# Second feed-forward rescheduled: residual x held in rotating SBUF slots and parked in DRAM, with a new per-chunk order for the gate/up products

A Trainium2 kernel in Tile, reviewed for correctness before it was run.

## The reference

~~~python
import math
import jax, jax.numpy as jnp
from jax import lax
import numpy as np
D_MODEL = 2048
BATCH = 1
SEQ = 256
DEPTH = 1
MIX_WIDTH = D_MODEL
ATTN_WIDTH = MIX_WIDTH // 2
CONV_WIDTH = MIX_WIDTH - ATTN_WIDTH
DIFF_HEAD_DIM = 64
DIFF_V_DIM = 2 * DIFF_HEAD_DIM
N_DIFF_HEADS = ATTN_WIDTH // DIFF_V_DIM
IN_COLS = 3 * ATTN_WIDTH + 2 * CONV_WIDTH
CONV_KERNEL = 31
D_FF = 5632
ROPE_THETA = 10000.0
Q_BLOCK = 128
RMS_EPS = 1e-6
LN_EPS = 1e-5
FFN_RESIDUAL_WEIGHT = 0.5
N_MOD = 9
POS_OFFSET_MAX = 1024
kernel_name = 'hybrid_diffattn_conformer_macaron_block'
def lambda_init(layer_idx):
    return 0.8 - 0.6 * math.exp(-0.3 * layer_idx)
def rms_norm(x, g, eps=RMS_EPS):
    xf = x.astype(jnp.float32)
    y = xf * lax.rsqrt(jnp.mean(xf * xf, axis=-1, keepdims=True) + eps)
    return (y * g.astype(jnp.float32)).astype(x.dtype)
def layer_norm(x, g, b, eps=LN_EPS):
    xf = x.astype(jnp.float32)
    mu = jnp.mean(xf, axis=-1, keepdims=True)
    var = jnp.mean(jnp.square(xf - mu), axis=-1, keepdims=True)
    y = (xf - mu) * lax.rsqrt(var + eps)
    return (y * g.astype(jnp.float32) + b.astype(jnp.float32)).astype(x.dtype)
def modulate(h, shift, scale):
    return h * (1 + scale[:, None, :]) + shift[:, None, :]
def swiglu(h, w_gu, w_down):
    gu = jnp.einsum('bsd,df->bsf', h, w_gu)
    g, u = jnp.split(gu, 2, axis=-1)
    return jnp.einsum('bsf,fd->bsd', jax.nn.silu(g) * u, w_down)
def rope_tables(positions):
    inv_freq = ROPE_THETA ** (-jnp.arange(0, DIFF_HEAD_DIM, 2, dtype=jnp.float32) / DIFF_HEAD_DIM)
    ang = positions.astype(jnp.float32)[..., None] * inv_freq
    return jnp.cos(ang), jnp.sin(ang)
def apply_rope(t, cos, sin):
    cos = cos[:, :, None, None, :]
    sin = sin[:, :, None, None, :]
    tf = t.astype(jnp.float32)
    t1, t2 = jnp.split(tf, 2, axis=-1)
    out = jnp.concatenate([t1 * cos - t2 * sin, t2 * cos + t1 * sin], axis=-1)
    return out.astype(t.dtype)
def diff_attention(q, k, v, lam):
    B, S, H, _, dk = q.shape
    dv = v.shape[-1]
    nb = S // Q_BLOCK
    scale = dk ** -0.5
    qb = q.reshape(B, nb, Q_BLOCK, H, 2, dk).transpose(1, 0, 2, 3, 4, 5)
    starts = jnp.arange(nb, dtype=jnp.int32) * Q_BLOCK
    key_idx = jnp.arange(S, dtype=jnp.int32)
    def block(args):
        qi, start = args
        s = jnp.einsum('bqhmd,bkhmd->bhmqk', qi, k).astype(jnp.float32) * scale
        q_idx = start + jnp.arange(Q_BLOCK, dtype=jnp.int32)
        causal = key_idx[None, :] <= q_idx[:, None]
        p = jax.nn.softmax(jnp.where(causal, s, -jnp.inf), axis=-1)
        a = p[:, :, 0] - lam * p[:, :, 1]
        return jnp.einsum('bhqk,bkhd->bqhd', a.astype(v.dtype), v)
    out = lax.map(block, (qb, starts))
    return out.transpose(1, 0, 2, 3, 4).reshape(B, S, H, dv)
def causal_depthwise_conv(u, w, b):
    K, C = w.shape
    y = lax.conv_general_dilated(u, w[:, None, :].astype(u.dtype), window_strides=(1,),
                                 padding=[(K - 1, 0)], dimension_numbers=('NWC', 'WIO', 'NWC'),
                                 feature_group_count=C)
    return y + b
def hybrid_mixer(h, cos, sin, w_in, q_norm, k_norm, lambda_q1, lambda_k1, lambda_q2, lambda_k2,
                 subln, conv_w, conv_b, conv_ln_g, conv_ln_b, w_out, lam_init):
    B, S, _ = h.shape
    proj = jnp.einsum('bsd,de->bse', h, w_in)
    q, k, v, conv_a, conv_g = jnp.split(
        proj, [ATTN_WIDTH, 2 * ATTN_WIDTH, 3 * ATTN_WIDTH, 3 * ATTN_WIDTH + CONV_WIDTH], axis=-1)
    q = q.reshape(B, S, N_DIFF_HEADS, 2, DIFF_HEAD_DIM)
    k = k.reshape(B, S, N_DIFF_HEADS, 2, DIFF_HEAD_DIM)
    v = v.reshape(B, S, N_DIFF_HEADS, DIFF_V_DIM)
    q = apply_rope(rms_norm(q, q_norm), cos, sin)
    k = apply_rope(rms_norm(k, k_norm), cos, sin)
    lam = (jnp.exp(jnp.sum(lambda_q1.astype(jnp.float32) * lambda_k1.astype(jnp.float32)))
           - jnp.exp(jnp.sum(lambda_q2.astype(jnp.float32) * lambda_k2.astype(jnp.float32)))
           + lam_init)
    attn = diff_attention(q, k, v, lam)
    attn = (rms_norm(attn, subln) * (1.0 - lam_init)).reshape(B, S, ATTN_WIDTH)
    u = conv_a * jax.nn.sigmoid(conv_g)
    u = causal_depthwise_conv(u, conv_w, conv_b)
    u = jax.nn.silu(layer_norm(u, conv_ln_g, conv_ln_b))
    merged = jnp.concatenate([attn, u], axis=-1)
    return jnp.einsum('bse,ed->bsd', merged, w_out)
def setup_inputs(seed: int = 0) -> dict:
    key = jax.random.key(seed)
    ks = jax.random.split(key, 32)
    f32 = jnp.float32
    D, F, L = D_MODEL, D_FF, DEPTH
    def nrm(k, shape, s):
        return jax.random.normal(k, shape, f32) * s
    gate_offset = jnp.repeat(jnp.tile(jnp.array([0.0, 0.0, 1.0], f32), 3), D)
    positions = (jnp.arange(SEQ, dtype=jnp.int32)[None, :]
                 + jax.random.randint(ks[2], (BATCH, 1), 0, POS_OFFSET_MAX, dtype=jnp.int32))
    return {
        'x': nrm(ks[0], (BATCH, SEQ, D), 1.0),
        'c': nrm(ks[1], (BATCH, D), 1.0),
        'positions': positions,
        'w_ada': nrm(ks[3], (L, D, N_MOD * D), 0.1 * D ** -0.5),
        'b_ada': nrm(ks[4], (L, N_MOD * D), 0.02) + gate_offset,
        'ffn1_norm': 1.0 + nrm(ks[5], (L, D), 0.02),
        'ffn1_w_gu': nrm(ks[6], (L, D, 2 * F), D ** -0.5),
        'ffn1_w_down': nrm(ks[7], (L, F, D), F ** -0.5),
        'mix_norm': 1.0 + nrm(ks[8], (L, D), 0.02),
        'w_in': nrm(ks[9], (L, D, IN_COLS), D ** -0.5),
        'q_norm': 1.0 + nrm(ks[10], (L, DIFF_HEAD_DIM), 0.02),
        'k_norm': 1.0 + nrm(ks[11], (L, DIFF_HEAD_DIM), 0.02),
        'lambda_q1': nrm(ks[12], (L, DIFF_HEAD_DIM), 0.1),
        'lambda_k1': nrm(ks[13], (L, DIFF_HEAD_DIM), 0.1),
        'lambda_q2': nrm(ks[14], (L, DIFF_HEAD_DIM), 0.1),
        'lambda_k2': nrm(ks[15], (L, DIFF_HEAD_DIM), 0.1),
        'subln': 1.0 + nrm(ks[16], (L, DIFF_V_DIM), 0.02),
        'conv_w': nrm(ks[17], (L, CONV_KERNEL, CONV_WIDTH), CONV_KERNEL ** -0.5),
        'conv_b': nrm(ks[18], (L, CONV_WIDTH), 0.02),
        'conv_ln_g': 1.0 + nrm(ks[19], (L, CONV_WIDTH), 0.02),
        'conv_ln_b': nrm(ks[20], (L, CONV_WIDTH), 0.02),
        'w_out': nrm(ks[21], (L, MIX_WIDTH, D), MIX_WIDTH ** -0.5),
        'ffn2_norm': 1.0 + nrm(ks[22], (L, D), 0.02),
        'ffn2_w_gu': nrm(ks[23], (L, D, 2 * F), D ** -0.5),
        'ffn2_w_down': nrm(ks[24], (L, F, D), F ** -0.5),
    }
def reference(x, c, positions, w_ada, b_ada, ffn1_norm, ffn1_w_gu, ffn1_w_down, mix_norm, w_in,
              q_norm, k_norm, lambda_q1, lambda_k1, lambda_q2, lambda_k2, subln, conv_w, conv_b,
              conv_ln_g, conv_ln_b, w_out, ffn2_norm, ffn2_w_gu, ffn2_w_down):
    cos, sin = rope_tables(positions)
    c_act = jax.nn.silu(c)
    for l in range(DEPTH):
        ada = jnp.einsum('bd,de->be', c_act, w_ada[l]) + b_ada[l]
        sh1, sc1, g1, shm, scm, gm, sh2, sc2, g2 = jnp.split(ada, N_MOD, axis=-1)
        h = modulate(rms_norm(x, ffn1_norm[l]), sh1, sc1)
        x = x + FFN_RESIDUAL_WEIGHT * g1[:, None, :] * swiglu(h, ffn1_w_gu[l], ffn1_w_down[l])
        h = modulate(rms_norm(x, mix_norm[l]), shm, scm)
        y = hybrid_mixer(h, cos, sin, w_in[l], q_norm[l], k_norm[l], lambda_q1[l], lambda_k1[l],
                         lambda_q2[l], lambda_k2[l], subln[l], conv_w[l], conv_b[l],
                         conv_ln_g[l], conv_ln_b[l], w_out[l], lambda_init(l))
        x = x + gm[:, None, :] * y
        h = modulate(rms_norm(x, ffn2_norm[l]), sh2, sc2)
        x = x + FFN_RESIDUAL_WEIGHT * g2[:, None, :] * swiglu(h, ffn2_w_gu[l], ffn2_w_down[l])
    return x
_drawn_inputs = setup_inputs
def setup_inputs(seed=0):
    import zlib
    import numpy as np
    out = dict(_drawn_inputs(seed))
    spreads = {}
    factors = {'ffn1_norm': 5.569,
     'mix_norm': 3.45,
     'q_norm': 6.116,
     'k_norm': 6.576,
     'lambda_q2': 200.0,
     'subln': 155.055,
     'conv_b': 14.206,
     'conv_ln_g': 179.092,
     'conv_ln_b': 186.564,
     'ffn2_norm': 29.802,
     'lambda_q1': 3.284}
    for name, (base, spread) in spreads.items():
        noise = np.random.default_rng([zlib.crc32(name.encode()), seed]).standard_normal(out[name].shape)
        drawn = base * np.exp(spread * noise) if base else spread * noise
        out[name] = __import__('jax').numpy.asarray(drawn.astype(out[name].dtype))
    for name, factor in factors.items():
        out[name] = (out[name] * factor).astype(out[name].dtype)
    return out
~~~

## The kernel before

This version passed the check below.

Parts that the change does not touch are left out, as marked.

~~~python
from collections import deque
from contextlib import ExitStack, nullcontext
import numpy as np
import concourse.bass as bass
import concourse.tile as tile
from concourse import mybir
from concourse._compat import with_exitstack
F32 = mybir.dt.float32
F32R = mybir.dt.float32r
BF16 = mybir.dt.bfloat16
I32 = mybir.dt.int32
U16 = mybir.dt.uint16
AF = mybir.ActivationFunctionType
ALU = mybir.AluOpType
AX = mybir.AxisListType
P = 128
D = 2048
S = 256
NT = 2
KT = 16
F = 5632
NCH = 22
NFT = 44
H = 8
DH = 64
CK = 31
UNITS = 3
PRE = 3
DVE_COLS = 2
SOONER = 150
AHEAD = 3
EXT = (1,) * 8 + (2,) * 4 + (3,) * 3
LOADS = [(0,), (1,), (2, 3), (4, 5), (6, 7)] + [(c,) for c in range(8, NCH)]
BY_TILE = 5
X_BEHIND = 2
AGAIN = [4, 5, 6]
EARLY = [[3, 8, 9], [4, 5, 6], [7, 10, 11], [12, 13, 14]]
EARLY_3 = [13, 14]
DUE = ((8, 4), (16, 6), (22, 8), (57, 16), (108, 24), (151, 32))
TAPS = (6, 5, 6, 6, 6, 6, 8, 6, 6, 6)
TAPS_OUT = 12
WIDE = tuple(range(CK - 9, CK - 1))
SEVEN = (3, 5, 8, 10, 13, 15, 17)
KEPT = 6
CROSSBAR = {0: False, 96: True}
RMS_EPS = 1e-6
LN_EPS = 1e-5
LAM_INIT = 0.8 - 0.6 * float(np.exp(-0.3 * 0))
NEG = -1e30
_COLS = {}
def _cols():
    pos = 0
    for name, n in (("c", KT), ("bada", 144), ("ident", P), ("n1", 16), ("nm", 16), ("n2", 16), ("convw", 8 * CK),
                    ("convb", 8), ("lng", 8), ("lnb", 8), ("subln", 1), ("qn", DH), ("kn", DH), ("lam", 4 * DH),
                    ("inv", 32), ("mask", P)):
        _COLS[name] = (pos, n)
        pos += n
    return pos
NCOLS = _cols()
@with_exitstack
def block_kernel(ctx: ExitStack, tc: tile.TileContext, x_in, pos_in, w_ada, small, w_gu1, w_dn1,
                 w_in, w_out, w_gu2, w_dn2, out):
    nc = tc.nc
    const = ctx.enter_context(tc.tile_pool(name="const", bufs=1))
    cbp = ctx.enter_context(tc.tile_pool(name="cbp", bufs=1))
    blkp = ctx.enter_context(tc.tile_pool(name="blkp", bufs=28))
    rawp = ctx.enter_context(tc.tile_pool(name="rawp", bufs=4))
    whp = ctx.enter_context(tc.tile_pool(name="whp", bufs=4))
    wlp = ctx.enter_context(tc.tile_pool(name="wlp", bufs=4))
    tmpp = ctx.enter_context(tc.tile_pool(name="tmpp", bufs=6))
    smp = ctx.enter_context(tc.tile_pool(name="smp", bufs=8))
    dramp = ctx.enter_context(tc.tile_pool(name="dramp", bufs=1, space=bass.MemoryType.DRAM))
    accp = ctx.enter_context(tc.tile_pool(name="accp", bufs=6, space=bass.MemoryType.PSUM))
    tpp = ctx.enter_context(tc.tile_pool(name="tpp", bufs=2, space=bass.MemoryType.PSUM))
    uid = [0]
# ... lines 76 to 78 left out
    def blk(shape, dtype=F32):
        return blkp.tile(shape, dtype, tag="blk", name=nm("blk"))
    def tmp(shape, dtype=F32):
        return tmpp.tile(shape, dtype, tag="tmp", name=nm("tmp"))
    def sm(shape, tag="sm"):
        return smp.tile(shape, F32, tag=tag, name=nm(tag))
    def acc_tile(shape=(P, 512)):
        return accp.tile(list(shape), F32, tag="acc", name=nm("acc"))
    def tp_tile(shape=(P, 512)):
        return tpp.tile(list(shape), F32, tag="tp", name=nm("tp"))
    cst = const.tile([P, NCOLS], F32, name="cst")
    pos_i = const.tile([P, NT], I32, name="pos_i")
    xall = const.tile([P, NT, D], F32, name="xall")
    x = [xall[:, :, n * 512:(n + 1) * 512] for n in range(4)]
    first_cols = _COLS["nm"][0]
    nc.sync.dma_start(out=cst[:, :first_cols], in_=small[:, :first_cols])
    def load_x(t):
        return nc.sync.dma_start(out=xall[:, t, :], in_=x_in[t * P:(t + 1) * P, :])
    load_x(0)
    def col(name):
        p0, n = _COLS[name]
        return cst[:, p0:p0 + n]
    ident = col("ident")
    c_col = const.tile([P, KT], F32, name="c_col")
    identb = const.tile([P, P], BF16, name="identb")
    maskb = const.tile([P, P], BF16, name="maskb")
    half = const.tile([P, 8], F32, name="half")
    nc.gpsimd.memset(half, -0.5)
    nc.scalar.activation(out=c_col, in_=col("c"), func=AF.Silu)
    c_bc = cbp.tile([P, D], F32, tag="c_bc", name="c_bc")
    for i in range(4):
        pc = acc_tile()
        for j in range(4):
            k = 4 * i + j
            nc.tensor.transpose(pc[:, j * P:(j + 1) * P], c_col[:, k:k + 1].to_broadcast([P, P]), ident)
        nc.scalar.copy(out=c_bc[:, i * 512:(i + 1) * 512], in_=pc)
    def rstd_of(ss, n, count, eps):
        nc.vector.tensor_scalar(out=ss, in0=ss, scalar1=1.0 / count, scalar2=eps, op0=ALU.mult, op1=ALU.add)
        nc.gpsimd.tensor_tensor(out=ss, in0=ss, in1=half[:, :n], op=ALU.pow)
    bg = deque()
    def fill(n):
        while n > 0 and bg:
            units, fn = bg.popleft()
            fn()
# ... lines 123 to 128 left out
    def tick():
        for e in later:
            e[0] -= 1
        while later and later[0][0] <= 0:
            later.pop(0)[1]()
    def flush():
# ... lines 135 to 137 left out
    def ada(j):
        g = j // 8
        if g not in ada_cols:
            ada_cols[g] = const.tile([P, 8], F32, name=f"ada{g}")
        raw = rawp.tile([P, D], F32, tag="raw", name=nm("raw"))
        nc.sync.dma_start(out=raw, in_=w_ada[j])
        nc.vector.tensor_tensor_reduce(out=raw, in0=raw, in1=c_bc, scale=1.0, scalar=0.0, op0=ALU.mult,
                                       op1=ALU.add, accum_out=ada_cols[g][:, j % 8:j % 8 + 1])
# ... lines 146 to 150 left out
    credit = [0.0]
    def ada_until(j):
        while ada_next[0] < j:
            ada(ada_next[0])
            ada_next[0] += 1
    def ada_due(rows):
# ... lines 157 to 162 left out
        ada_until(j0)
    def ada_share(r, limit):
        credit[0] += r
        while credit[0] >= 1.0:
# ... lines 167 to 171 left out
    scales = const.tile([P, 3 * KT], F32, name="scales")
    def modulation(base, k, norm):
        if (base, k) not in mods and base > 0:
# ... lines 175 to 177 left out
            G = scales[:, base // 3 + k0:base // 3 + k0 + 4]
# ... lines 179 to 182 left out
        elif (base, k) not in mods:
# ... lines 184 to 186 left out
            G = scales[:, base // 3 + k:base // 3 + k + 1]
# ... lines 188 to 191 left out
    def first_modulation():
        ada_cols[0] = const.tile([P, 8], F32, name="ada0")
# ... lines 194 to 209 left out
    def gate(base, scale):
# ... lines 211 to 216 left out
        def rest():
            tp = tp_tile()
            nc.tensor.transpose(tp[:KT, :P], g, ident)
            row = tmp([KT, P])
            nc.scalar.copy(out=row, in_=tp[:KT, :P])
            line = dramp.tile([KT, P], F32, name=nm("gate_line"))
            nc.sync.dma_start(out=line, in_=row)
            for pr in range(2):
                b = blk([P, 2, 512])
                src = line[8 * pr:8 * pr + 8, :].rearrange("k p -> (k p)").partition_broadcast(P)
                nc.sync.dma_start(out=b.rearrange("p a b -> p (a b)"), in_=src)
                res.extend((b[:, 0, :], b[:, 1, :]))
        after_tiles(1, rest)
        return res
    w_dma = [None]
    def w_tile(src, held=False, ks=(0, 4), small_raw=False):
        k0, n = ks[0], ks[1] - ks[0]
        src = src.rearrange("p (k n) -> p k n", k=4)
        if not small_raw:
            raw = rawp.tile([P, 4, 512], F32, tag="raw", name=nm("raw"))
            w_dma[0] = nc.sync.dma_start(out=raw[:, :n, :], in_=src[:, k0:k0 + n, :])
        views = {}
        for h in range(0, n, 2):
            m = min(2, n - h)
            if small_raw:
                part = blk([P, 2, 512])
                w_dma[0] = nc.sync.dma_start(out=part[:, :m, :], in_=src[:, k0 + h:k0 + h + m, :])
                rw = part[:, :m, :]
            else:
                rw = raw[:, h:h + m, :]
            hi = blk([P, 2, 512], F32R) if held else whp.tile([P, 2, 512], F32R, tag="whi", name=nm("whi"))
            nc.scalar.copy(out=hi[:, :m, :], in_=rw)
            lo = blk([P, 2, 512], F32R) if held else wlp.tile([P, 2, 512], F32R, tag="wlo", name=nm("wlo"))
            nc.vector.tensor_sub(out=lo[:, :m, :], in0=rw, in1=hi[:, :m, :].bitcast(F32))
            for j in range(m):
                views[k0 + h + j] = (hi[:, j, :], lo[:, j, :])
        return lambda j: views[j]
    def w_first(cs, held):
        n = len(cs)
        raw = blk([P, 2, 512])
        w_dma[0] = nc.sync.dma_start(out=raw[:, :n, :], in_=w_gu1[cs[0]:cs[0] + n, 0].rearrange("c p n -> p c n")[:, :, :512])
        hi = blk([P, 2, 512], F32R) if held else whp.tile([P, 2, 512], F32R, tag="whi", name=nm("whi"))
        lo = blk([P, 2, 512], F32R) if held else wlp.tile([P, 2, 512], F32R, tag="wlo", name=nm("wlo"))
        def split():
            nc.scalar.copy(out=hi[:, :n, :], in_=raw[:, :n, :])
            nc.vector.tensor_sub(out=lo[:, :n, :], in0=raw[:, :n, :], in1=hi[:, :n, :].bitcast(F32))
        return [lambda j, i=i: (hi[:, i, :], lo[:, i, :]) for i in range(n)], split
    def mm3(acc, a, w, start, stop, lo_last=False):
        ah, al = a
        wh, wl = w
        nc.tensor.matmul(acc, ah, wh, start=start, stop=False)
        if lo_last:
            nc.tensor.matmul(acc, al, wh, start=False, stop=False)
            return nc.tensor.matmul(acc, ah, wl, start=False, stop=stop)
        nc.tensor.matmul(acc, ah, wl, start=False, stop=False)
        return nc.tensor.matmul(acc, al, wh, start=False, stop=stop)
    last_mm = [None]
    def behind(t):
        return tc.issue_after(last_mm[0].ins) if t else nullcontext()
    def mm_tile(accs, w, act, k0, start, stop, ts=(0, 1), ks=(0, 4)):
        for j in range(*ks):
            for t in ts:
                last_mm[0] = mm3(accs[t], act(k0 + j, t), w(j), start and j == ks[0], stop and j == ks[1] - 1)
        tick()
    def split_from_psum(tp, hi, lo):
        nc.scalar.copy(out=hi, in_=tp)
        nc.vector.tensor_sub(out=lo, in0=tp, in1=hi.bitcast(F32))
    def square_sum(n, t, dst, vec=False):
        q = tmp([P, 512])
        if vec:
            nc.vector.tensor_tensor_reduce(out=q, in0=x[n][:, t, :], in1=x[n][:, t, :], scale=1.0, scalar=0.0,
                                           op0=ALU.mult, op1=ALU.add, accum_out=dst[:, t, n:n + 1])
            return
        nc.scalar.activation(out=q, in_=x[n][:, t, :], func=AF.Square, accum_out=dst[:, t, n:n + 1])
    class Norm:
        def __init__(self, base, norm, ss_, dve_cols=2):
            self.base, self.norm, self.ss, self.dve_cols = base, norm, ss_, dve_cols
            self.r = [None] * NT
            self.hh, self.hl = [None] * 4, [None] * 4
# ... lines 296 to 302 left out
        def begin(self, kb, t, vec):
            if self.r[t] is None:
                self.rstd(t)
            if self.hh[kb] is None:
                self.hh[kb], self.hl[kb] = blk([P, 4, S], F32R), blk([P, 4, S], F32R)
            xn = tmp([P, 512])
            if vec:
# ... lines 310 to 313 left out
        def transposed(self, xn):
            tp = tp_tile((P, 4, P))
            for j in range(4):
                nc.tensor.transpose(tp[:, j, :], xn[:, j * P:(j + 1) * P], ident)
            return tp, tmp([P, 4, P])
        def tile(self, src, hf, dst):
            k, ts = dst
            G, SH = modulation(self.base, k, self.norm)
# ... lines 322 to 325 left out
        def begin_first(self):
            self.hh[0], self.hl[0] = blk([P, 4, S], F32R), blk([P, 4, S], F32R)
            tps = [tp_tile((P, 2, S)) for _ in range(2)]
            self.raws = [tps[j // 2][:, j % 2, :] for j in range(4)]
# ... lines 330 to 340 left out
        def piece(self, kb, t, fine=False):
# ... lines 342 to 345 left out
            if fine:
                tp, hf = self.transposed(xn)
                for j in range(4):
                    self.tile(tp[:, j, :], hf[:, j, :], (4 * kb + j, slice(t * P, (t + 1) * P)))
# ... lines 350 to 352 left out
        def complete(self, kb, t):
# ... lines 354 to 358 left out
            for j in range(4):
                G, SH = modulation(self.base, 4 * kb + j, self.norm)
# ... lines 361 to 366 left out
            nc.vector.tensor_sub(out=lo, in0=hf, in1=hi.bitcast(F32))
        def act(self, k, t):
            self.complete(k // 4, t)
            sl_ = (slice(None), k % 4, slice(t * P, (t + 1) * P))
            return self.hh[k // 4][sl_], self.hl[k // 4][sl_]
    HOLD = 3
    HOLD_DN = 3
    def down_strassen(w_dn, aT, a_act, gate_of, evac_last, share, pend, finish):
        order = ((0, 0), (0, 1), (1, 0), (1, 1))
        kept = {}
        in_c_bc = cbp.tile([P, 2, 2, 4, P], F32R, tag="c_bc", name="in_c_bc")
        def sums_of(c):
# ... lines 379 to 389 left out
            i = SEVEN.index(c)
            keep = i < KEPT
            if keep:
                if i < 2:
                    sp = in_c_bc[:, i]
                else:
                    sp = blk([P, 2, 4, P], F32R)
                hi, lo = sp[:, 0], sp[:, 1]
            else:
                hi, lo = tmp([P, 4, P], F32R), tmp([P, 4, P], F32R)
            nc.scalar.copy(out=hi, in_=q)
            nc.vector.tensor_sub(out=lo, in0=q, in1=hi.bitcast(F32))
            res = [(hi[:, i], lo[:, i]) for i in range(4)]
# ... lines 403 to 405 left out
        def split(src, n):
            hi = whp.tile([P, 2, 512], F32R, tag="whi", name=nm("whi"))
            lo = wlp.tile([P, 2, 512], F32R, tag="wlo", name=nm("wlo"))
            nc.scalar.copy(out=hi[:, :n, :], in_=src)
            nc.vector.tensor_sub(out=lo[:, :n, :], in0=src, in1=hi[:, :n, :].bitcast(F32))
            return [(hi[:, i, :], lo[:, i, :]) for i in range(n)]
        gbc = None
        todo = []
        plain = [acc_tile() for _ in range(4)]
        for np_ in range(2):
            seven = [None] * 4
            held = []
            def place(i, np_=np_):
                t, n = order[i][0], 2 * np_ + order[i][1]
                return t, n, x[n][:, t, :]
            def final(i, acc, place=place):
                t, n, xs = place(i)
                m = tmp([P, 512])
                nc.vector.tensor_mul(out=m, in0=acc, in1=gbc[n])
                nc.vector.tensor_add(out=xs, in0=xs, in1=m)
            def store(i, place=place):
                t, n, xs = place(i)
                nc.sync.dma_start(out=out[t * P:(t + 1) * P, n * 512:(n + 1) * 512], in_=xs)
            for c in range(NCH):
                share()
                first, last = c == 0, c == NCH - 1
                if c in SEVEN:
                    raw = rawp.tile([P, 4, 512], F32, tag="raw", name=nm("raw"))
                    nc.sync.dma_start(out=raw, in_=w_dn[np_, c].rearrange("p (k n) -> p k n", k=4))
                    s1, s2, s3, s4 = sums_of(c)
                    (b11,) = split(raw[:, 0:1, :], 1)
                    b21, b22 = split(raw[:, 2:4, :], 2)
                    nc.vector.tensor_sub(out=raw[:, 0:2, :], in0=raw[:, 1:4:2, :], in1=raw[:, 0:2, :])
                    t1, t3 = split(raw[:, 0:2, :], 2)
                    nc.vector.tensor_sub(out=raw[:, 3, :], in0=raw[:, 3, :], in1=raw[:, 0, :])
                    nc.vector.tensor_sub(out=raw[:, 2, :], in0=raw[:, 2, :], in1=raw[:, 3, :])
                    t4, t2 = split(raw[:, 2:4, :], 2)
                    go, end = c == SEVEN[0], c == SEVEN[-1]
                    if go:
                        if np_ == 0:
                            seven = [acc_tile(), acc_tile(), tp_tile(), tp_tile()]
                        else:
                            seven = [acc_tile() for _ in range(4)]
                    mm3(seven[0], a_act(2 * c, 0), b11, go, end)
                    mm3(plain[0], a_act(2 * c + 1, 0), b21, False, False)
                    mm3(plain[1], s4, b22, False, False)
                    mm3(seven[1], s1, t1, go, end)
                    mm3(seven[3], s3, t3, go, end)
                    mm3(seven[2], s2, t2, go, end)
                    mm3(plain[2], a_act(2 * c + 1, 1), t4, False, False)
                    tick()
                    if end:
                        p1, p5, p6, p7 = seven
                        u = [tmp([P, 512]) for _ in range(5)]
                        last_pair = np_ == 1
                        nc.scalar.copy(out=u[0], in_=p1)
                        nc.vector.tensor_add(out=u[4], in0=p6, in1=u[0])
                        def step_1(u=u, p5=p5):
# ... lines 464 to 475 left out
                        else:
                            todo += [step_1, step_2, step_3]
                    continue
                w = w_tile(w_dn[np_, c])
                if np_ == 1 and c >= NCH - 2:
                    held.append((c, w))
                    if todo:
                        todo.pop(0)()
                    continue
                for k in range(2):
                    for i, (t, n) in enumerate(order):
                        mm3(plain[i], a_act(2 * c + k, t), w(2 * k + n), first and k == 0, last and k == 1)
                tick()
                if first and np_ == 0:
                    while pend:
                        finish(*pend.pop(0))
                    gbc = gate_of()
                if todo:
                    todo.pop(0)()
            if np_ == 0:
                while todo:
                    todo.pop(0)()
                def done(i, acc, u, place=place):
                    t, n, xs = place(i)
                    nc.vector.tensor_add(out=u, in0=acc, in1=u)
                    nc.vector.tensor_mul(out=u, in0=u, in1=gbc[n])
                    nc.vector.tensor_add(out=xs, in0=xs, in1=u)
                    nc.sync.dma_start(out=out[t * P:(t + 1) * P, n * 512:(n + 1) * 512], in_=xs)
                todo += [lambda p=plain, u=u: (done(0, p[0], u[0]), done(1, p[1], u[1])),
                         lambda p=plain, u=u: (done(2, p[2], u[2]), done(3, p[3], u[3]))]
                plain = [acc_tile(), acc_tile(), tp_tile(), tp_tile()]
                continue
            assert not todo
            for i, (t, n) in enumerate(order):
                with tc.issue_after(last_mm[0].ins) if i else nullcontext():
                    for c, w in held:
                        for k in range(2):
                            last_mm[0] = mm3(plain[i], a_act(2 * c + k, t), w(2 * k + n), False,
                                             c == NCH - 1 and k == 1)
                if i < 3:
                    final(i, plain[i])
                    store(i)
                else:
                    evac_last(2 + n, plain[i], t, gbc[2 + n])
    def ffn(st, w_gu, w_dn, gate_base, ada_a, ada_b, nxt, again, early, early_3):
        base = st.base
        act = st.act
        rows = [0]
        def ada_a_share(n):
            rows[0] += n
            if base == 0:
                ada_due(rows[0])
            else:
                ada_share(ada_a[0] * n / 4, ada_a[1])
        parts = [None] * NCH
        last_part = [None]
        def stage_a(c, w, accs, ts, n=4):
            mm_tile(accs, w, act, 0, True, True, ts, (0, n))
            if parts[c] is None:
                parts[c] = blk([P, NT, 512])
            for t in ts:
                last_part[0] = nc.scalar.copy(out=parts[c][:, t, :], in_=accs[t])
        def pieces(after=None):
            for kb in range(1, 4 if after and not any(e < 4 for e in ext) else 3):
                if ada_next[0] >= base + 8 * kb + 8:
                    with tc.issue_after(after.ins) if after else nullcontext():
                        for t in range(NT):
                            st.piece(kb, t)
        ext = [4] * NCH
        if not st.done:
            begun = [0]
            ws = {}
            def load(i):
                cs = LOADS[i]
                if ext[cs[0]] == 1:
                    views, split = w_first(cs, X_BEHIND < i < BY_TILE)
                    ws.update(zip(cs, views))
                    if i < BY_TILE:
                        return split
                    split()
                else:
                    ws[cs[0]] = w_tile(w_gu[cs[0], 0], False, (0, ext[cs[0]]), ext[cs[0]] < 4)
            def begin_ready():
                while begun[0] < 4 and base + 2 * begun[0] + 2 <= ada_next[0]:
                    st.tile(st.raws[begun[0]], tmp([P, S]), (begun[0], slice(0, S)))
                    begun[0] += 1
            for c in range(NCH):
                ext[c] = EXT[c] if c < len(EXT) else 4
            st.begin_first()
# ... lines 565 to 577 left out
            def first(t):
                st.tile(st.raws[0][:, t * P:(t + 1) * P], tmp([P, P]), (0, slice(t * P, (t + 1) * P)))
            def products(i, t):
                for c in LOADS[i]:
                    acc = acc_tile()
                    mm3(acc, act(0, t), ws[c](0), True, True, i > 0 and t == 0)
                    if parts[c] is None:
                        parts[c] = blk([P, NT, 512])
                    last_part[0] = nc.scalar.copy(out=parts[c][:, t, :], in_=acc)
            with tc.manual_schedule(engines={mybir.EngineType.Activation, mybir.EngineType.DVE, mybir.EngineType.PE}):
                split[0]()
# ... lines 589 to 601 left out
                with tc.issue_after(last_load.ins):
                    ada_due(rows[0])
                modulation(base, 1, st.norm)
                products(4, 0)
                for i in range(BY_TILE):
# ... lines 607 to 611 left out
            for i in range(BY_TILE, len(LOADS) + AHEAD):
                if i < len(LOADS):
# ... lines 614 to 616 left out
                    with tc.issue_after(w_dma[0].ins), tc.issue_after(st.last.ins):
                        ada_a_share(ext[LOADS[i][0]] * len(LOADS[i]))
                        begin_ready()
                if i >= BY_TILE + AHEAD:
                    cs = LOADS[i - AHEAD]
                    assert begun[0] >= ext[cs[0]]
                    for c in cs:
                        stage_a(c, ws[c], [acc_tile() for _ in range(NT)], (0, 1), ext[c])
                    pieces()
        else:
            first = [(c, w_tile(w_gu[c, 0], c > 0), [acc_tile() for _ in range(NT)]) for c in range(3)]
            for t in range(NT):
                for c, w, accs in first:
                    stage_a(c, w, accs, (t,))
            with tc.issue_after(st.last.ins):
                ada_a_share(12)
            for c in range(3, NCH):
                w = w_tile(w_gu[c, 0])
                stage_a(c, w, [acc_tile() for _ in range(NT)], (0, 1))
                ada_a_share(4)
                pieces()
        def segments(c, first, last):
            left = [(0, (ext[c], 4))] if first == 0 and ext[c] < 4 else []
            return left + [(pc, (0, 4)) for pc in range(max(first, 1), last)]
        def add_part(c, accs):
            for t in range(NT):
                nc.vector.tensor_add(out=parts[c][:, t, :], in0=accs[t], in1=parts[c][:, t, :])
        start_of = [0] * NCH
        for g in again:
            n = 4 - ext[g]
            w = w_tile(w_gu[g, 0], False, (ext[g], 4))
            accs = [acc_tile() for _ in range(NT)]
            mm_tile(accs, w, act, 0, True, True, (0, 1), (ext[g], 4))
            ext[g] = 4
            add_part(g, accs)
            ada_a_share(n)
            pieces(last_part[0])
        for i_g, g in enumerate(early):
            if nxt is norm_m and i_g == 0:
                with tc.issue_after(w_dma[0].ins):
                    nc.sync.dma_start(out=cst[:, first_cols:], in_=small[:, first_cols:])
                    nc.sync.dma_start(out=pos_i, in_=pos_in)
            accs, begun_ = {}, {}
            for c in g:
                accs[c] = [acc_tile() for _ in range(NT)]
                begun_[c] = ext[c] < 4
                if ext[c] < 4:
                    w = w_tile(w_gu[c, 0], False, (ext[c], 4))
                    mm_tile(accs[c], w, act, 0, True, False, (0, 1), (ext[c], 4))
                    ada_a_share(4 - ext[c])
                    ext[c] = 4
                    pieces(last_part[0])
            for c in g:
                upto = 3 if c in early_3 else 2
                for pc in range(1, upto):
                    ada_until(base + 8 * pc + 8)
                    pieces(last_part[0])
                    w = w_tile(w_gu[c, pc])
                    mm_tile(accs[c], w, act, 4 * pc, pc == 1 and not begun_[c], pc == upto - 1)
                    ada_a_share(4)
                add_part(c, accs[c])
                start_of[c] = upto
        aT = [None] * NCH
        def finish(c, accs):
            p = parts[c]
            m = tmp([P, NT, 256]) if CROSSBAR[base] else p[:, :, 256:]
            for t in range(NT):
                nc.vector.tensor_add(out=p[:, t, :], in0=accs[t], in1=p[:, t, :])
                nc.scalar.activation(out=p[:, t, :256], in_=p[:, t, :256], func=AF.Silu)
                nc.vector.tensor_mul(out=m[:, t, :], in0=p[:, t, :256], in1=p[:, t, 256:])
            if CROSSBAR[base]:
                planes, turned = p[:, 0, :].bitcast(U16), p[:, 1, :].bitcast(U16)
                nc.scalar.copy(out=planes.rearrange("p (b f) -> p b f", b=2),
                               in_=m.rearrange("p t f -> p (t f)").bitcast(U16).rearrange("p (f b) -> p b f", b=2))
            def rest():
                if CROSSBAR[base]:
                    nc.sync.dma_start_transpose(out=turned.rearrange("p (j s) -> p j s", s=P), in_=planes)
                    after_tiles(1, joined)
                    return
                tp = tp_tile((P, 2, S))
                for t in range(NT):
                    for i in range(2):
                        nc.tensor.transpose(tp[:, i, t * P:(t + 1) * P], m[:, t, i * P:(i + 1) * P], ident)
                halves(tp)
            def joined():
                src = p[:, 0, :].rearrange("p (i t s) -> p i t s", i=2, t=NT)
                nc.scalar.copy(out=src.bitcast(U16).rearrange("p i t (s b) -> p b t i s", b=2),
                               in_=turned.rearrange("p (b t i s) -> p b t i s", b=2, t=NT, i=2))
                halves(src.rearrange("p i t s -> p i (t s)"))
            def halves(src):
                a = blk([P, 2, 2, S], F32R)
                split_from_psum(src, a[:, 0], a[:, 1])
                aT[c] = a
            after_tiles(1, rest)
        groups = [[0, 1, 2]] + [[c] for c in range(3, NCH)]
        pend = []
        for g in groups:
            accs = {c: [acc_tile() for _ in range(NT)] for c in g}
            for i, (pc, ks) in enumerate(segments(g[0], start_of[g[0]], 4)):
                ada_until(base + 8 * pc + 8)
                pieces(last_part[0])
                for c in g:
                    w = w_tile(w_gu[c, pc], False, ks)
                    mm_tile(accs[c], w, act, 4 * pc, i == 0, pc == 3, (0, 1), ks)
                    ext[c] = 4
                    if len(g) > 1:
                        ada_a_share(ks[1] - ks[0])
                        pieces(last_part[0])
                    else:
                        ada_share(ada_b[0], ada_b[1])
                    if i == 0:
                        while pend:
                            finish(*pend.pop(0))
            for c in g:
                pend.append((c, accs[c]))
# ... lines 732 to 734 left out
        gbc = None
        def evac_last(n, acc, t, g):
            for h in range(2):
                cs = slice(256 * h, 256 * h + 256)
                m = tmp([P, 256])
                nc.vector.tensor_mul(out=m, in0=acc[:, cs], in1=g[:, cs])
                nc.vector.tensor_add(out=x[n][:, t, cs], in0=x[n][:, t, cs], in1=m)
                nc.sync.dma_start(out=out[t * P:(t + 1) * P, n * 512 + 256 * h:n * 512 + 256 * h + 256],
                                  in_=x[n][:, t, cs])
        def evac(n, accs, ts=(0, 1)):
# ... lines 745 to 749 left out
        if nxt is None:
            down_strassen(w_dn, aT, a_act, lambda: gate(gate_base, 0.5), evac_last, lambda: ada_share(*ada_b),
                          pend, finish)
            return
        prev = None
        for n in range(4):
            accs = [acc_tile() for _ in range(NT)]
            held = []
            for pc in range(11):
                hold = n == 3 and pc >= 11 - HOLD_DN
                w = w_tile(w_dn[n, pc], hold and pc > 11 - HOLD_DN)
                ada_share(ada_b[0], ada_b[1])
# ... lines 762 to 787 left out
    nlam = const.tile([P, 1], F32, name="nlam")
    sl = const.tile([P, 1], F32, name="sl")
    lsum = const.tile([P, 2], F32, name="lsum")
    def attention_constants():
        nc.vector.tensor_copy(out=identb, in_=ident)
        nc.vector.tensor_copy(out=maskb, in_=col("mask"))
        pos_f = const.tile([P, NT], F32, name="pos_f")
        nc.vector.tensor_copy(out=pos_f, in_=pos_i)
        ang = const.tile([P, NT, 32], F32, name="ang")
# ... lines 797 to 822 left out
        for name, sc in (("qn", 0.125), ("kn", 1.0)):
            g = col(name)
            gc = const.tile([P, NT, DH], F32, name=f"gc_{name}")
            gs = const.tile([P, NT, DH], F32, name=f"gs_{name}")
# ... lines 827 to 896 left out
    def qk_chunk(name, g, accs):
# ... lines 898 to 917 left out
        for t in range(NT):
# ... lines 919 to 926 left out
            A = tmp([P, 8, DH])
            nc.vector.tensor_mul(out=A, in0=a3, in1=gc[:, t, :].unsqueeze(1).to_broadcast([P, 8, DH]))
            B = tmp([P, 8, DH])
# ... lines 930 to 1135 left out
    def evac_out(n, accs, ts=(0, 1)):
        for t in ts:
            m = tmp([P, 512])
            nc.vector.tensor_mul(out=m, in0=accs[t], in1=gbc[n])
            nc.vector.tensor_add(out=x[n][:, t, :], in0=x[n][:, t, :], in1=m)
            square_sum(n, t, norm2.ss)
    accs = {}
    def out_tile(n, pc, w, start, stop):
        if start:
            accs[n] = [acc_tile() for _ in range(NT)]
        mm_tile(accs[n], w, m_act, 4 * pc, start, stop)
    gbc = None
    for i, (n, pc) in enumerate([(n, pc) for pc in range(4) for n in range(3)]):
        w = w_tile(w_out[n, pc])
        if i == 0:
            fill(put_off)
            attention_step(len(probs) + len(avq))
        if i < 2:
            fill(TAPS_OUT)
        if i == 2:
            drain()
            conv_ln()
            gbc = gate(80, 1.0)
        while m_parts[pc] < NT:
            later.pop(0)[1]()
        out_tile(n, pc, w, pc == 0, pc == 3)
    flush()
    out_tile(3, 0, w_tile(w_out[3, 0]), True, False)
    held = [(pc, w_tile(w_out[3, pc], True)) for pc in range(1, 4)]
    for n in range(3):
        evac_out(n, accs[n])
    ada_until(104)
    for t in range(NT):
        with behind(t):
            for pc, w in held:
                mm_tile(accs[3], w, m_act, 4 * pc, False, pc == 3, (t,))
        evac_out(3, accs[3], (t,))
        norm2.piece(0, t, True)
    ffn(norm2, w_gu2, w_dn2, 128, (0.78, 128), (0.5, 144), None, [], [[3], [4], [5]], [])
def _f(a):
    return np.ascontiguousarray(a)
def _layout(inputs):
    g = {k: np.asarray(v) for k, v in inputs.items()}
    def cols(v, n):
        return v.reshape(n, P).T
    order = []
    for sh, sc, gt in ((0, 1, 2), (3, 4, 5), (6, 7, 8)):
        for k in range(KT):
# ... lines 1184 to 1192 left out
    conv_w = g["conv_w"][0].T.reshape(8, P, CK).transpose(1, 0, 2).reshape(P, 8 * CK)
    parts = {
        "c": cols(g["c"][0], KT), "bada": b_ada, "n1": cols(g["ffn1_norm"][0], 16), "nm": cols(g["mix_norm"][0], 16),
        "n2": cols(g["ffn2_norm"][0], 16), "convw": conv_w, "convb": cols(g["conv_b"][0], 8),
# ... lines 1197 to 1200 left out
    }
    small = np.concatenate([parts[n] for n in _COLS], axis=1)
    def tiles(w, cols_list):
        k = w.shape[0]
        w4 = w.reshape(k // 512, 4, P, -1)
        res = np.empty((len(cols_list), k // 512, P, 4, 512), w.dtype)
        for i, cl in enumerate(cols_list):
            o = 0
            for a, b in cl:
                res[i, :, :, :, o:o + b - a] = w4[..., a:b].transpose(0, 2, 1, 3)
                o += b - a
        return res.reshape(len(cols_list), k // 512, P, 2048)
    gu = [[(256 * c, 256 * c + 256), (F + 256 * c, F + 256 * c + 256)] for c in range(NCH)]
    dn = [[(512 * n, 512 * n + 512)] for n in range(4)]
    wi = [[(3072 + 256 * c, 3328 + 256 * c), (4096 + 256 * c, 4352 + 256 * c)] for c in range(4)]
# ... lines 1216 to 1225 left out
def kernel(**inputs):
# ... lines 1227 to 1230 left out
    for name, a in _layout(inputs).items():
        arrays[f"in_{name}_dram"] = a
        args.append(nc.dram_tensor(f"in_{name}_dram", a.shape, mybir.dt.from_np(a.dtype), kind="ExternalInput").ap())
    o = nc.dram_tensor("out_0_dram", (S, D), F32, kind="ExternalOutput").ap()
# ... lines 1235 to 1239 left out
~~~

## The change

The residual `x` moves from a fixed 16 KiB tile into four slots of the `blk` pool. During the second feed-forward it is copied to DRAM, so that its slots can serve other tiles until the down projection fetches it back. In that feed-forward the first fourteen chunks run one, two or three quarters of the contraction ahead, by `AHEAD_2`. The rest is finished in the mixed order `REST_2`, which spreads weight loads and modulation rows more evenly. The freed space also lets all seven Strassen operand sums be kept for the second column pair (`KEPT = 7`).

~~~diff
--- before.py
+++ after.py
@@ -40,10 +40,12 @@
 TAPS = (6, 5, 6, 6, 6, 6, 8, 6, 6, 6)
 TAPS_OUT = 12
 WIDE = tuple(range(CK - 9, CK - 1))
 SEVEN = (3, 5, 8, 10, 13, 15, 17)
-KEPT = 6
+KEPT = 7
 CROSSBAR = {0: False, 96: True}
+AHEAD_2 = (1,) * 6 + (2,) * 4 + (3,) * 4
+REST_2 = (0, 1, 14, 15, 2, 6, 10, 16, 17, 3, 7, 11, 18, 19, 4, 8, 12, 20, 21, 5, 9, 13)
 RMS_EPS = 1e-6
 LN_EPS = 1e-5
 LAM_INIT = 0.8 - 0.6 * float(np.exp(-0.3 * 0))
 NEG = -1e30
@@ -62,9 +64,9 @@
                  w_in, w_out, w_gu2, w_dn2, out):
     nc = tc.nc
     const = ctx.enter_context(tc.tile_pool(name="const", bufs=1))
     cbp = ctx.enter_context(tc.tile_pool(name="cbp", bufs=1))
-    blkp = ctx.enter_context(tc.tile_pool(name="blkp", bufs=28))
+    blkp = ctx.enter_context(tc.tile_pool(name="blkp", bufs=32))
     rawp = ctx.enter_context(tc.tile_pool(name="rawp", bufs=4))
     whp = ctx.enter_context(tc.tile_pool(name="whp", bufs=4))
     wlp = ctx.enter_context(tc.tile_pool(name="wlp", bufs=4))
     tmpp = ctx.enter_context(tc.tile_pool(name="tmpp", bufs=6))
@@ -87,14 +89,15 @@
     def tp_tile(shape=(P, 512)):
         return tpp.tile(list(shape), F32, tag="tp", name=nm("tp"))
     cst = const.tile([P, NCOLS], F32, name="cst")
     pos_i = const.tile([P, NT], I32, name="pos_i")
-    xall = const.tile([P, NT, D], F32, name="xall")
-    x = [xall[:, :, n * 512:(n + 1) * 512] for n in range(4)]
+    x = [blk([P, NT, 512]) for _ in range(4)]
     first_cols = _COLS["nm"][0]
     nc.sync.dma_start(out=cst[:, :first_cols], in_=small[:, :first_cols])
     def load_x(t):
-        return nc.sync.dma_start(out=xall[:, t, :], in_=x_in[t * P:(t + 1) * P, :])
+        for n in range(4):
+            ld = nc.sync.dma_start(out=x[n][:, t, :], in_=x_in[t * P:(t + 1) * P, n * 512:(n + 1) * 512])
+        return ld
     load_x(0)
     def col(name):
         p0, n = _COLS[name]
         return cst[:, p0:p0 + n]
@@ -260,24 +263,25 @@
         def split():
             nc.scalar.copy(out=hi[:, :n, :], in_=raw[:, :n, :])
             nc.vector.tensor_sub(out=lo[:, :n, :], in0=raw[:, :n, :], in1=hi[:, :n, :].bitcast(F32))
         return [lambda j, i=i: (hi[:, i, :], lo[:, i, :]) for i in range(n)], split
-    def mm3(acc, a, w, start, stop, lo_last=False):
+    def mm3(acc, a, w, start, stop, lo_last=False, more=False):
         ah, al = a
         wh, wl = w
-        nc.tensor.matmul(acc, ah, wh, start=start, stop=False)
+        nc.tensor.matmul(acc, ah, wh, start=start, stop=False, skip_group_check=more)
         if lo_last:
             nc.tensor.matmul(acc, al, wh, start=False, stop=False)
             return nc.tensor.matmul(acc, ah, wl, start=False, stop=stop)
-        nc.tensor.matmul(acc, ah, wl, start=False, stop=False)
-        return nc.tensor.matmul(acc, al, wh, start=False, stop=stop)
+        nc.tensor.matmul(acc, ah, wl, start=False, stop=False, skip_group_check=more)
+        return nc.tensor.matmul(acc, al, wh, start=False, stop=stop, skip_group_check=more)
     last_mm = [None]
     def behind(t):
         return tc.issue_after(last_mm[0].ins) if t else nullcontext()
     def mm_tile(accs, w, act, k0, start, stop, ts=(0, 1), ks=(0, 4)):
         for j in range(*ks):
             for t in ts:
-                last_mm[0] = mm3(accs[t], act(k0 + j, t), w(j), start and j == ks[0], stop and j == ks[1] - 1)
+                go = start[t] if isinstance(start, tuple) else start
+                last_mm[0] = mm3(accs[t], act(k0 + j, t), w(j), go and j == ks[0], stop and j == ks[1] - 1)
         tick()
     def split_from_psum(tp, hi, lo):
         nc.scalar.copy(out=hi, in_=tp)
         nc.vector.tensor_sub(out=lo, in0=tp, in1=hi.bitcast(F32))
@@ -428,8 +432,11 @@
                 nc.sync.dma_start(out=out[t * P:(t + 1) * P, n * 512:(n + 1) * 512], in_=xs)
             for c in range(NCH):
                 share()
                 first, last = c == 0, c == NCH - 1
+                if c == 16:
+                    fetch(2 * np_)
+                    fetch(2 * np_ + 1)
                 if c in SEVEN:
                     raw = rawp.tile([P, 4, 512], F32, tag="raw", name=nm("raw"))
                     nc.sync.dma_start(out=raw, in_=w_dn[np_, c].rearrange("p (k n) -> p k n", k=4))
                     s1, s2, s3, s4 = sums_of(c)
@@ -516,8 +523,15 @@
                     final(i, plain[i])
                     store(i)
                 else:
                     evac_last(2 + n, plain[i], t, gbc[2 + n])
+    xd = dramp.tile([P, 4, NT, 512], F32, name="x_kept")
+    def spill(n):
+        if n < 4:
+            nc.sync.dma_start(out=xd[:, n], in_=x[n])
+    def fetch(n):
+        x[n] = blk([P, NT, 512])
+        nc.sync.dma_start(out=x[n], in_=xd[:, n])
     def ffn(st, w_gu, w_dn, gate_base, ada_a, ada_b, nxt, again, early, early_3):
         base = st.base
         act = st.act
         rows = [0]
@@ -541,8 +555,9 @@
                     with tc.issue_after(after.ins) if after else nullcontext():
                         for t in range(NT):
                             st.piece(kb, t)
         ext = [4] * NCH
+        start_of = [0] * NCH
         if not st.done:
             begun = [0]
             ws = {}
             def load(i):
@@ -629,20 +644,30 @@
                 for c, w, accs in first:
                     stage_a(c, w, accs, (t,))
             with tc.issue_after(st.last.ins):
                 ada_a_share(12)
-            for c in range(3, NCH):
-                w = w_tile(w_gu[c, 0])
-                stage_a(c, w, [acc_tile() for _ in range(NT)], (0, 1))
-                ada_a_share(4)
-                pieces()
+            for c, n in enumerate(AHEAD_2):
+                start_of[c] = n
+                if c < 3:
+                    continue
+                accs = [acc_tile() for _ in range(NT)]
+                for pc in range(n):
+                    ada_until(base + 8 * pc + 8)
+                    pieces()
+                    w = w_tile(w_gu[c, pc])
+                    mm_tile(accs, w, act, 4 * pc, pc == 0, pc == n - 1)
+                    ada_a_share(4)
+                    pieces()
+                parts[c] = blk([P, NT, 512])
+                for t in range(NT):
+                    last_part[0] = nc.scalar.copy(out=parts[c][:, t, :], in_=accs[t])
+                spill(c - 3)
         def segments(c, first, last):
             left = [(0, (ext[c], 4))] if first == 0 and ext[c] < 4 else []
             return left + [(pc, (0, 4)) for pc in range(max(first, 1), last)]
         def add_part(c, accs):
             for t in range(NT):
                 nc.vector.tensor_add(out=parts[c][:, t, :], in0=accs[t], in1=parts[c][:, t, :])
-        start_of = [0] * NCH
         for g in again:
             n = 4 - ext[g]
             w = w_tile(w_gu[g, 0], False, (ext[g], 4))
             accs = [acc_tile() for _ in range(NT)]
@@ -676,13 +701,13 @@
                     ada_a_share(4)
                 add_part(c, accs[c])
                 start_of[c] = upto
         aT = [None] * NCH
-        def finish(c, accs):
-            p = parts[c]
+        def finish(c, accs, us=None):
+            p = parts[c] or blk([P, NT, 512])
             m = tmp([P, NT, 256]) if CROSSBAR[base] else p[:, :, 256:]
             for t in range(NT):
-                nc.vector.tensor_add(out=p[:, t, :], in0=accs[t], in1=p[:, t, :])
+                nc.vector.tensor_add(out=p[:, t, :], in0=accs[t], in1=us[t] if us else p[:, t, :])
                 nc.scalar.activation(out=p[:, t, :256], in_=p[:, t, :256], func=AF.Silu)
                 nc.vector.tensor_mul(out=m[:, t, :], in0=p[:, t, :256], in1=p[:, t, 256:])
             if CROSSBAR[base]:
                 planes, turned = p[:, 0, :].bitcast(U16), p[:, 1, :].bitcast(U16)
@@ -707,9 +732,9 @@
                 a = blk([P, 2, 2, S], F32R)
                 split_from_psum(src, a[:, 0], a[:, 1])
                 aT[c] = a
             after_tiles(1, rest)
-        groups = [[0, 1, 2]] + [[c] for c in range(3, NCH)]
+        groups = [[0, 1, 2]] + [[c] for c in range(3, NCH)] if base == 0 else [[c] for c in REST_2]
         pend = []
         for g in groups:
             accs = {c: [acc_tile() for _ in range(NT)] for c in g}
             for i, (pc, ks) in enumerate(segments(g[0], start_of[g[0]], 4)):
@@ -1157,8 +1182,10 @@
             conv_ln()
             gbc = gate(80, 1.0)
         while m_parts[pc] < NT:
             later.pop(0)[1]()
+        if pc > 1:
+            ada_share(1.0, 110)
         out_tile(n, pc, w, pc == 0, pc == 3)
     flush()
     out_tile(3, 0, w_tile(w_out[3, 0]), True, False)
     held = [(pc, w_tile(w_out[3, pc], True)) for pc in range(1, 4)]
@@ -1170,9 +1197,9 @@
             for pc, w in held:
                 mm_tile(accs[3], w, m_act, 4 * pc, False, pc == 3, (t,))
         evac_out(3, accs[3], (t,))
         norm2.piece(0, t, True)
-    ffn(norm2, w_gu2, w_dn2, 128, (0.78, 128), (0.5, 144), None, [], [[3], [4], [5]], [])
+    ffn(norm2, w_gu2, w_dn2, 128, (1.0, 128), (0.35, 144), None, [], [], [])
 def _f(a):
     return np.ascontiguousarray(a)
 def _layout(inputs):
     g = {k: np.asarray(v) for k, v in inputs.items()}
~~~

## The check

The check is the build for the chip, then a run in the instruction-level simulator with its race detector on. The run must end, and the outputs must be finite and agree with the reference within bounds. The ways it can end:

A. it passes
B. a data race: two accesses to the same memory (SBUF, PSUM or DRAM) that nothing orders, a PSUM bank conflict among them
C. a semaphore race: a wait that different increments can meet, or an increment or clear that is not ordered with a wait and can change what the wait sees
D. deadlock or hang: instructions wait on each other for ever, whether the build finds the cycle, the simulator stops, or the run times out
E. NaN or inf turns up in an output or on the way
F. wrong values: finite, but they differ from the reference by more than the check allows
G. a read of memory that was never written or still holds another tile's data, or an access out of bounds
H. the build refuses the kernel: no space, an operand or instruction that the hardware rules do not allow, or a check of the builder such as low-precision accumulation
I. the chip stops the program with an error

## The review, before the run

**Space.** `xall` took 2·2048·4 = 16 KiB per partition. Four more `blk` slots of 4 KiB take the same, so the SBUF total does not move. `load_x(0)` writes the `x` tiles first, which leaves 28 slots for the rest until `x` is spilled, as before.

**Slots in the second FFN.**
- After the `AHEAD_2` loop there are 14 `parts`, at most 8 `hh`/`hl` tiles and the not yet released `x` tiles.
- Each finished chunk swaps a part for an `aT` tile. Chunks 14 to 21 add eight, giving at most 22 + 8 = 30 plus one or two in transit.
- In the down projection: 22 `aT`, 2 gate tiles, 5 kept sums (`i` from 2 to 6) and 2 fetched `x` tiles make 31 of 32.
- No slot deadlock is visible.

**Spill and fetch.** `spill(n)` reads `x[n]` after its last update by `evac_out`. `piece(3, t)` still reads the old `x[3]` tile, whose release waits for all its readers. `fetch` rebinds `x[n]` at `c == 16`, before `done`, `final` and `evac_last`, and `place` looks up `x[n]` when called. `xd` is a Tile DRAM tile, so write then read is ordered. Safe.

**Coverage and order.** `REST_2` names all 22 chunks once. Chunk 13 comes last, and its `aT` is needed only at `c == 13` of the down projection, many ticks later. Safe.

**PSUM.** Each chunk still takes two of six `acc` banks. Every group starts with `start` on its first product. `more` stays False and no caller passes a tuple as `start`, so matmul behaviour is unchanged. Both are unused, as is `us`, which suggests that a consumer is missing.

**Least trusted place: chunks 14 to 21 in the second FFN.** The old loop `for c in range(3, NCH)` ran `stage_a` on every chunk. That computed quarter 0 and wrote `parts[c]`. The new loop is `for c, n in enumerate(AHEAD_2)`, and `AHEAD_2` has 6 + 4 + 4 = 14 entries, so it stops at c = 13. For c = 14 to 21:
- `parts[c]` is still `None` and `start_of[c]` is 0.
- `ext = [4] * NCH` is never lowered in this branch, so `segments(14, 0, 4)` has an empty `left`. It returns only `range(max(0, 1), 4)`, which is quarters 1, 2 and 3. Quarter 0 (k = 0 to 3) is never multiplied.
- The group loop still does `pend.append((c, accs[c]))`, so `finish(*pend.pop(0))` arrives with `us=None`.
- `p = parts[c] or blk([P, NT, 512])` makes a fresh tile. The next instruction is `tensor_add(out=p[:, t, :], in0=accs[t], in1=us[t] if us else p[:, t, :])`, which reads `p` before anything has written it.

The first victim is chunk 14, third in `REST_2`. It is finished during chunk 15's first segment. By then the `blk` slots have been through many tiles, so `p` gets a recycled slot whose bytes still belong to an earlier tile. The simulator refuses such a read. Were the bytes never written, they would be NaN.

With defined bytes the result would still be wrong: eight of 22 chunks lack a quarter of the contraction and have stale data added. No other line initialises `p` or supplies quarter 0. The unwritten read comes before any output comparison.

**Rest.** `ada_share(1.0, 110)` only brings modulation rows forward. The `ada_until` calls cover the rows that each quarter needs. `in_c_bc` and the sum arithmetic are untouched by `KEPT = 7`.

Chances: A 3%, B 1%, C 1%, D 4%, E 6%, F 4%, G 75%, H 5%, I 1%.

Forecast: G

## The result

The version read memory that it had not written, or went out of bounds.

~~~text
RuntimeError: Attempt to read data for sbuf tensor blk_1951_10640 (id: 1690) accessed memory that's potentially conflicting with
  - blk_1682_9163 (line 82, id: 1458)
~~~

## The repair

A later version passed the same check. Against the failing version:

~~~diff
--- before.py
+++ after.py
@@ -657,19 +657,19 @@
                     mm_tile(accs, w, act, 4 * pc, pc == 0, pc == n - 1)
                     ada_a_share(4)
                     pieces()
                 parts[c] = blk([P, NT, 512])
                 for t in range(NT):
                     last_part[0] = nc.scalar.copy(out=parts[c][:, t, :], in_=accs[t])
                 spill(c - 3)
         def segments(c, first, last):
             left = [(0, (ext[c], 4))] if first == 0 and ext[c] < 4 else []
-            return left + [(pc, (0, 4)) for pc in range(max(first, 1), last)]
+            return left + [(pc, (0, 4)) for pc in range(max(first, 1) if base == 0 else first, last)]
         def add_part(c, accs):
             for t in range(NT):
                 nc.vector.tensor_add(out=parts[c][:, t, :], in0=accs[t], in1=parts[c][:, t, :])
         for g in again:
             n = 4 - ext[g]
             w = w_tile(w_gu[g, 0], False, (ext[g], 4))
             accs = [acc_tile() for _ in range(NT)]
             mm_tile(accs, w, act, 0, True, True, (0, 1), (ext[g], 4))
             ext[g] = 4
@@ -700,21 +700,23 @@
                     mm_tile(accs[c], w, act, 4 * pc, pc == 1 and not begun_[c], pc == upto - 1)
                     ada_a_share(4)
                 add_part(c, accs[c])
                 start_of[c] = upto
         aT = [None] * NCH
         def finish(c, accs, us=None):
             p = parts[c] or blk([P, NT, 512])
             m = tmp([P, NT, 256]) if CROSSBAR[base] else p[:, :, 256:]
             for t in range(NT):
-                nc.vector.tensor_add(out=p[:, t, :], in0=accs[t], in1=us[t] if us else p[:, t, :])
-                nc.scalar.activation(out=p[:, t, :256], in_=p[:, t, :256], func=AF.Silu)
-                nc.vector.tensor_mul(out=m[:, t, :], in0=p[:, t, :256], in1=p[:, t, 256:])
+                gu = p[:, t, :] if us or parts[c] else accs[t]
+                if us or parts[c]:
+                    nc.vector.tensor_add(out=gu, in0=accs[t], in1=us[t] if us else gu)
+                nc.scalar.activation(out=p[:, t, :256], in_=gu[:, :256], func=AF.Silu)
+                nc.vector.tensor_mul(out=m[:, t, :], in0=p[:, t, :256], in1=gu[:, 256:])
             if CROSSBAR[base]:
                 planes, turned = p[:, 0, :].bitcast(U16), p[:, 1, :].bitcast(U16)
                 nc.scalar.copy(out=planes.rearrange("p (b f) -> p b f", b=2),
                                in_=m.rearrange("p t f -> p (t f)").bitcast(U16).rearrange("p (f b) -> p b f", b=2))
             def rest():
                 if CROSSBAR[base]:
                     nc.sync.dma_start_transpose(out=turned.rearrange("p (j s) -> p j s", s=P), in_=planes)
                     after_tiles(1, joined)
                     return
~~~

## Which parts matter

Each of these was run through the same check:

- only the part of the repair at lines 666 to 666 (from `return left + [(pc, (0, 4)) for pc in range(max(first, 1), last)]`) of the failing version: read memory that it had not written, or went out of bounds, as before
- only the part of the repair at lines 709 to 711 (from `nc.vector.tensor_add(out=p[:, t, :], in0=accs[t], in1=us[t] if us else`) of the failing version: gave wrong values ("output 0 (1, 256, 2048): relative error 3.642e-01 (under 2e-2 is asked for); farthest at (0, 127, 1079): 114.34966278076172 for -562.4429931640625")

## Why

**The fault.** The edit shortened the loop that runs the second feed-forward's products ahead, but `segments` still assumed that loop covered every chunk, and `finish`, which the same edit gave a fallback tile, still added that tile as if it held a partial sum. Before, `for c in range(3, NCH)` called `stage_a` on each chunk, which multiplied quarter 0 of the contraction and wrote `parts[c]`. Now `for c, n in enumerate(AHEAD_2)` stops after 6 + 4 + 4 = 14 entries, at chunk 13. For chunks 14 to 21, `parts[c]` stays `None` and `start_of[c]` stays 0.

**First consequence.** `segments(c, 0, 4)` has an empty `left`, because `ext[c]` is 4. It then returns `range(max(first, 1), last)`, that is quarters 1, 2 and 3. The `max` was right when quarter 0 had always been done elsewhere. For these eight chunks nothing does it.

**Second consequence.** `finish` takes `p = parts[c] or blk([P, NT, 512])`, a fresh tile. No visible caller passes `us`, so the first instruction on it is `nc.vector.tensor_add(out=p[:, t, :], in0=accs[t], in1=us[t] if us else p[:, t, :])`. That instruction is both the first write, which gives the tile its slot, and a read of bytes the tile has never written. The slot had already served another tile. The message says this: the read for `blk_1951_10640` meets bytes of `blk_1682_9163`. Its `line 82` counts out to the `return blkp.tile(...)` in `blk`, so the earlier tile came from the same pool.

**The repair.** Both parts are needed, and the runs of parts decide it.

- The change in `segments` makes the second feed-forward start at `first` instead of `max(first, 1)`. Chunks 14 to 21 then get all four quarters. Alone it still ended in the unwritten read, because `finish` was unchanged.
- The change in `finish` skips the addition when there is neither `us` nor `parts[c]`. `gu` becomes `accs[t]`, and the Silu and the multiply read the PSUM tile directly. Alone it removed the tool error, but the output was wrong by 3.642e-01, because quarter 0 was still missing. By itself it removes the unwritten read and leaves the missing quarter.

Together they are a cure: the accumulators hold the whole sum, and nothing is added from an unwritten tile. For `base == 0`, `segments` keeps its old rule. The `us` alternative in the new `finish` has no visible caller and plays no part here.

The spilling and fetching of `x`, the 32 `blk` slots and `KEPT = 7` have nothing to do with the failure. The repair leaves them in place and the later version passes.

**Not settled.** The message does not say which chunk was being finished or what `blk_1682_9163` held. By the visible code chunk 14 comes first, since it is the first of the eight in `REST_2`.

## On a chip

Yes, by the code: the missing quarter is an arithmetic error wherever the kernel runs, and the run with only the `finish` part repaired shows its size in the simulator. The stale read would add whatever the recycled slot held to the gate and up sums of eight chunks, which would give wrong numbers; no chip run is shown.

## The review in hindsight

The review was right. The deciding step was counting `AHEAD_2` against the 22 chunks: "`AHEAD_2` has 6 + 4 + 4 = 14 entries, so it stops at c = 13." It then followed chunks 14 to 21 to both places that had depended on the old loop, `segments` and `finish`.

It ranked the two consequences correctly. It put the unwritten read before any comparison of outputs, and it held that "With defined bytes the result would still be wrong". The run with only the `finish` part repaired, which adds no stale bytes, showed that the missing quarter alone gives wrong values, with a relative error of 3.642e-01.

It also noticed that `us` had no caller, so no visible call supplied another addend in place of `parts[c]`. Its slot count of 31 of 32 fits the later version, which passes with the same pool.

Its statement that chunk 14 is "finished during chunk 15's first segment" follows from the visible lines, but the message does not confirm the chunk.

## What to carry to other kernels

When a loop over all items is cut to a part of them, list everything it left behind for each item (tiles written, indices set, partial products done) and check every later reader for the items now skipped. A fallback that allocates a fresh tile, such as `parts[c] or blk(...)`, must be followed to its first instruction: if that instruction also reads the tile, it is an unwritten read. Removing such a read can leave a quieter error behind, as here, where the sum still lacked a quarter and came out finite and wrong.
